# A change to a kernel

A Trainium2 kernel in raw Bass. Each change is traced through the code before it is run; then its result is given, and at the end why.

## The inputs

From the reference program:

~~~python
D_MODEL = 2048
BATCH = 1
SEQ = 256
DEPTH = 1
CHUNK = 64
EPS = 1e-6
NEG_INF = -1e30
D_MIX = D_MODEL
SSD_HEADS = 16
SSD_HEAD_DIM = (D_MIX // 2) // SSD_HEADS
D_SSD = SSD_HEADS * SSD_HEAD_DIM
SSD_GROUPS = 2
D_STATE = 128
CONV_WIDTH = 4
CONV_DIM = D_SSD + 2 * SSD_GROUPS * D_STATE
ATT_HEADS = 16
ATT_KV_HEADS = 2
ATT_HEAD_DIM = (D_MIX - D_SSD) // ATT_HEADS
D_ATT = ATT_HEADS * ATT_HEAD_DIM
D_KV = ATT_KV_HEADS * ATT_HEAD_DIM
WINDOW = 128
WINDOW_CHUNKS = WINDOW // CHUNK
IN_SPLITS = (D_SSD, D_SSD + CONV_DIM, D_SSD + CONV_DIM + SSD_HEADS,
             D_SSD + CONV_DIM + SSD_HEADS + D_ATT,
             D_SSD + CONV_DIM + SSD_HEADS + D_ATT + D_KV)
IN_PROJ_DIM = D_SSD + CONV_DIM + SSD_HEADS + D_ATT + 2 * D_KV
PEER_HEADS = 8
PEER_N_KEYS = 128
PEER_N_EXPERTS = PEER_N_KEYS * PEER_N_KEYS
PEER_QUERY_DIM = 256
PEER_HALF = PEER_QUERY_DIM // 2
PEER_TOPK = 16
PEER_TOKEN_BLOCK = 128
kernel_name = "hybrid_ssd_swa_sink_peer_block"
def setup_inputs(seed: int = 0) -> dict:
    key = jax.random.key(seed)
    ks = jax.random.split(key, 18)
    f32 = jnp.float32
    nl = DEPTH
    def nrm(k, shape, scale):
        return jax.random.normal(k, shape, f32) * scale
    def gain(k, shape):
        return 1.0 + 0.02 * jax.random.normal(k, shape, f32)
    dt0 = jnp.exp(jax.random.uniform(ks[5], (nl, SSD_HEADS), f32, math.log(1e-3), math.log(1e-1)))
    return {
        "x": nrm(ks[0], (BATCH, SEQ, D_MODEL), 1.0),
        "norm1_g": gain(ks[1], (nl, D_MODEL)),
        "w_in": nrm(ks[2], (nl, D_MODEL, IN_PROJ_DIM), D_MODEL ** -0.5),
        "conv_w": nrm(ks[3], (nl, CONV_WIDTH, CONV_DIM), CONV_WIDTH ** -0.5),
        "conv_b": nrm(ks[4], (nl, CONV_DIM), 0.02),
        "dt_bias": dt0 + jnp.log(-jnp.expm1(-dt0)),
        "a_log": jnp.log(jax.random.uniform(ks[6], (nl, SSD_HEADS), f32, 1.0, 16.0)),
        "d_skip": gain(ks[7], (nl, SSD_HEADS)),
        "ssd_norm_g": gain(ks[8], (nl, D_SSD)),
        "attn_sinks": nrm(ks[9], (nl, ATT_HEADS), 0.5),
        "attn_norm_g": gain(ks[10], (nl, D_ATT)),
        "w_out": nrm(ks[11], (nl, D_MIX, D_MODEL), D_MIX ** -0.5),
        "norm2_g": gain(ks[12], (nl, D_MODEL)),
        "peer_wq": nrm(ks[13], (nl, D_MODEL, PEER_HEADS * PEER_QUERY_DIM), D_MODEL ** -0.5),
        "peer_keys": nrm(ks[14], (nl, PEER_HEADS, 2, PEER_N_KEYS, PEER_HALF), PEER_HALF ** -0.5),
        "peer_u": nrm(ks[15], (nl, PEER_N_EXPERTS, D_MODEL), D_MODEL ** -0.5),
        "peer_v": nrm(ks[16], (nl, PEER_N_EXPERTS, D_MODEL), PEER_HEADS ** -0.5),
        "norm_f_g": gain(ks[17], (D_MODEL,)),
    }
def setup_inputs(seed=0):
    import zlib
    import numpy as np
    out = dict(_drawn_inputs(seed))
    spreads = {}
    factors = {'conv_b': 2.71,
     'd_skip': 18.557,
     'ssd_norm_g': 12.06,
     'attn_sinks': 8.0,
     'attn_norm_g': 11.344,
     'norm2_g': 10.62,
     'norm_f_g': 7.97}
    for name, (base, spread) in spreads.items():
        noise = np.random.default_rng([zlib.crc32(name.encode()), seed]).standard_normal(out[name].shape)
        drawn = base * np.exp(spread * noise) if base else spread * noise
        out[name] = __import__('jax').numpy.asarray(drawn.astype(out[name].dtype))
    for name, factor in factors.items():
        out[name] = (out[name] * factor).astype(out[name].dtype)
    return out
~~~

## The kernel

This version passes the check below. Parts that the changes do not touch are left out, as marked.

~~~python
from contextlib import ExitStack
import concourse.bass as bass
from concourse import mybir
F32 = mybir.dt.float32
F32R = mybir.dt.float32r
U32 = mybir.dt.uint32
ALU = mybir.AluOpType
ACT = mybir.ActivationFunctionType
AX = mybir.AxisListType.X
ds = bass.ds
P = 128
T = 256
D = 2048
KT = D // P
TB = T // P
SSD_HEADS, HEAD_DIM, GROUPS = 16, 64, 2
D_SSD = SSD_HEADS * HEAD_DIM
SSD_TILES = D_SSD // P
CONV_W = 4
CONV_TILES = SSD_TILES + 2 * GROUPS
PEER_HEADS, TOPK, N_KEYS = 8, 16, 128
# ... lines 22 to 26 left out
C_Z = C_Q + SSD_TILES
C_OUT = N_IN
C_WQ = C_OUT + KT
C_U = C_WQ + 2 * PEER_HEADS
# ... lines 31 to 37 stand in the diff
BATCH_CHUNKS = ROUTE_SPAN * BATCH_STEPS
BATCH = BATCH_STEPS * TOPK
ZERO_CHUNKS = 4
PIECE = 1024
H_PARTS = 4
RING = 4
# ... lines 44 to 54 left out
        self.eng, self.sem, self.n, self.here = eng, sem, 0, 0
# ... lines 56 to 67 left out
def build(nc, x_t, small, id_iota, w_in, w_out, w_q, keys, u_tab, v_tab, g_f, out):
    h_scratch = nc.dram_tensor("h_scratch", (P, KT * T), F32).ap()
    gate_scratch = nc.dram_tensor("gate_scratch", (N_KEYS, P, T), F32).ap()
    gate_cells = gate_scratch.rearrange("r c (t o) -> (r c t) o", o=1)
    with ExitStack() as ctx:
        def sb(stack, name, cols, dt=F32):
            return stack.enter_context(nc.sbuf_tensor(name, [P, cols], dt))
        def sem(name):
            return ctx.enter_context(nc.semaphore(name))
        raw = sb(ctx, "raw", RING * PIECE)
        high = sb(ctx, "high", RING * PIECE, F32R)
# ... lines 79 to 93 stand in the diff
        g_last = sb(ctx, "g_last", D)
        sb(ctx, "unused", KT * T - D)
        w_hi = sb(ctx, "w_hi", 2 * T, F32R)
        w_lo = sb(ctx, "w_lo", 2 * T, F32R)
# ... lines 98 to 103 stand in the diff
        QZ = XBC + CONV_TILES * T
        conv_in = view(CONV_IN, CONV_TILES * UP).rearrange("p (c u) -> p c u", u=UP)
        X_TOK = H_T
        x_tok = view(X_TOK, TB * D_SSD)
# ... lines 108 to 117 left out
        assert TAIL + 2 * BLK + 4 * T + 4 * SSD_HEADS <= N_KEYS * T
        cs_rows = view(SQ, SSD_HEADS * BLK)
        DT = SQ + SSD_HEADS * BLK
        dtv = [big[0:SSD_HEADS, DT + k * T:DT + (k + 1) * T] for k in range(6)]
        cs = big[0:SSD_HEADS, DT + 6 * T:DT + 6 * T + BLK]
        decay = big[0:SSD_HEADS, DT + 6 * T + BLK:DT + 6 * T + BLK + 1]
# ... lines 124 to 131 left out
        key_t = view(CONV_IN, 2 * PEER_HEADS * N_KEYS)
        SCORES = QZ
        q_t = [view(XBC + k * T, T) for k in range(2)]
# ... lines 135 to 150 left out
        assert ROUTE >= (ROUTE_CHUNKS + 8) * T and PICKS + 768 <= SCORES
        rs_v, rs_r = (view(XBC + (2 + 3 * k) * T, 3 * T) for k in range(2))
        h_sq = [view(XBC + (8 + k) * T, T) for k in range(2)]
        h_sum = view(XBC + 10 * T, T)
        rstd1 = view(TAIL + 2 * BLK + 3 * T + 4 * SSD_HEADS, T)
        def sm(name, lo=0, n=None):
            at, size = _small[name]
            return side[:, at + lo:at + lo + (size if n is None else n)]
# ... lines 159 to 164 stand in the diff
        x_in = [sem(f"x_in{k}") for k in range(4)]
        keys_in = sem("keys_in")
        raw_in = [sem(f"raw_in{k}") for k in range(RING)]
        hi_done = sem("hi_done")
        lo_done = sem("lo_done")
        used = sem("used")
        taken = sem("taken")
# ... lines 172 to 176 left out
        xh_ok = sem("xh_ok")
        xl_ok = sem("xl_ok")
        tile_ok = sem("tile_ok")
        tile_hi = sem("tile_hi")
        tile_lo = sem("tile_lo")
# ... lines 182 to 207 left out
        p_ok = sem("p_ok")
        pn_ok = sem("pn_ok")
        pt_ok = sem("pt_ok")
        pt_out = sem("pt_out")
# ... lines 212 to 217 stand in the diff
        soft_in = sem("soft_in")
        soft_exp = sem("soft_exp")
        picks_ok = sem("picks_ok")
        zeros_ok = sem("zeros_ok")
        cleared = sem("cleared")
# ... lines 223 to 235 left out
        def slot(t, s):
            return t[:, s * PIECE:(s + 1) * PIECE]
        block = ctx.enter_context(nc.Block())
        @block.sync
        def _(sp):
            def load(c, par, src):
                for half in range(2):
                    s = 2 * par + half
                    if not (isinstance(c, int) and c < 2):
                        sp.wait_ge(lo_done, 2 * c + half - 3)
                    sp.dma_start(slot(raw, s), src[:, half * PIECE:(half + 1) * PIECE]).then_inc(raw_in[s], 16)
            def load_all(tab, first, count, extra=None):
                with sp.Fori(0, count // 2) as i:
# ... lines 249 to 267 left out
            def clear(group):
                dst = gate_scratch[ds(ZERO_CHUNKS * group, ZERO_CHUNKS)].rearrange("r c t -> c r t")
                src = zeros.rearrange("p (o t) -> p o t", o=1).broadcast_to([P, ZERO_CHUNKS, T])
                sp.dma_start(dst, src).then_inc(cleared, 16)
# ... lines 272 to 274 left out
            sp.wait_ge(taken, C_WQ)
            sp.dma_start(h_scratch, h_sb).then_inc(h_saved, 16)
            load_all(u_tab, C_U, N_KEYS)
            def gate_load(e, par):
                sp.dma_start(gate_in[par], gate_scratch[e]).then_inc(gate_back[par], 16)
# ... lines 280 to 285 left out
            sp.wait_ge(used, 2 * C_V_TAB)
# ... lines 287 to 302 left out
            for tb in range(TB):
                for q in range(2):
                    sp.wait_ge(last_ok, 2 * tb + q + 1)
                    n = D // 2
                    sp.dma_start(out[tb * P:(tb + 1) * P, q * n:(q + 1) * n],
                                 big[:, (2 * tb + q) * n:(2 * tb + q + 1) * n]).then_inc(stored, 16)
            sp.wait_ge(stored, 16 * 2 * TB)
        @block.gpsimd
        def _(pool):
            pool.wait_ge(squared, 4)
            n, done = KT * T // 2, 0
            while n >= T:
                ins = nc.gpsimd.tensor_tensor(out=sq_sb[:, 0:n], in0=sq_sb[:, 0:n], in1=sq_sb[:, n:2 * n], op=ALU.add)
# ... lines 316 to 322 left out
            nc.gpsimd.tensor_tensor(
# ... lines 324 to 326 left out
                op=ALU.mult).then_inc(rows_ok, 1)
            pool.wait_ge(cleared, 16 * (N_KEYS // ZERO_CHUNKS))
            for r in range(ROUTE_STEPS):
# ... lines 330 to 333 left out
                for at in range(r * TOPK, (r + 1) * TOPK):
                    nc.gpsimd.indirect_dma_start(
                        out=gate_cells, out_offset=bass.IndirectOffsetOnAxis(ap=cells_sb[:, at:at + 1], axis=0),
                        in_=gates_sb[:, at:at + 1], in_offset=None, compute_op=ALU.add).then_inc(scattered[r], 16)
        @block.scalar
        def _(act):
            def cut_high(c, par):
                for half in range(2):
                    s = 2 * par + half
                    act.wait_ge(raw_in[s], 16 * ((c - par) // 2 + 1) if isinstance(c, int) else 8 * (c - par) + 16)
# ... lines 344 to 360 stand in the diff
                a, b = q * 4 * T, (q + 1) * 4 * T
                nc.scalar.activation(sq_sb[:, a:b], x_sb[:, a:b], ACT.Square).then_inc(squared, 1)
            cut_high(1, 1)
# ... lines 364 to 369 left out
            with act.Fori(0, CONV_TILES // 2) as i:
# ... lines 371 to 379 left out
            for b in range(4):
                act.wait_ge(tr_ok, b + 1)
                nc.scalar.activation(x_tok[:, b * 512:(b + 1) * 512], ps[:, 4 + b, :], ACT.Copy).then_inc(tok_ok, 1)
# ... lines 383 to 388 left out
            with act.Fori(0, SSD_TILES // 2) as i:
# ... lines 390 to 394 left out
            def take_pt(s, j):
                act.wait_ge(pt_ok, s + 1)
                nc.scalar.activation(prob_t[j], ps[:, 4:6, 0:BLK], ACT.Copy).then_inc(pt_out, 1)
            def take_o(s):
                act.wait_ge(o_ok, s + 1)
                nc.scalar.activation(big[:, ds(Y_T + SSD_TILES * T + s * T, T)], ps[:, 6, 0:T],
                                     ACT.Copy).then_inc(o_out, 1)
# ... lines 402 to 419 left out
            def square_y(q):
                a, b = q * 4 * T, (q + 1) * 4 * T
                nc.scalar.activation(sq_sb[:, a:b], y_sb[:, a:b], ACT.Square).then_inc(squared, 1)
            z_first = view(QZ + SSD_TILES * T, (SSD_TILES - 1) * T)
            z_last = view(QZ + (2 * SSD_TILES - 1) * T, T)
            def early_z():
                act.wait_ge(taken, C_OUT - 1)
                nc.scalar.activation(z_first, z_first, ACT.Silu).then_inc(z_ok, 1)
            act.wait_ge(y_out, SSD_HEADS)
            act.wait_ge(taken, C_Z)
            scale_q(0, 0)
            att_step(0, 0, True)
            with act.Fori(0, SSD_TILES // 2 - 1) as i:
# ... lines 433 to 437 left out
            act.wait_ge(taken, C_OUT)
# ... lines 439 to 445 left out
            act.wait_ge(mix_ok, 2)
            square_y(1)
            root(1, rs_v[:, 0:T], rs_r[:, 0:T])
# ... lines 449 to 459 stand in the diff
            for m in range(2):
                out_step(m, m)
            with act.Fori(1, KT // 2) as i:
                for j in range(2):
                    out_step(2 * i + j, j)
# ... lines 465 to 485 stand in the diff
                        expert_step(C_U + 2 * i + j, (C_U + j) % 2)
            def soften(b):
# ... lines 488 to 494 stand in the diff
                expert_pairs(done, BATCH_CHUNKS * (b + 1) + 2)
                done = BATCH_CHUNKS * (b + 1) + 2
                soften(b)
            expert_pairs(done, ROUTE_CHUNKS + 8)
            act.wait_ge(picks_ok, ROUTE_BATCHES)
            expert_pairs(ROUTE_CHUNKS + 8, N_KEYS - 2)
            def round_w(e, par):
                act.wait_ge(w_ok, e + 1)
                if not (isinstance(e, int) and e < 2):
                    act.wait_ge(used, 2 * (C_V_TAB + e - 2) + 2)
# ... lines 505 to 510 stand in the diff
                    e = 1 + 2 * i + j
                    par = (C_V_TAB + 1 + j) % 2
                    cut_high(C_V_TAB + e, par)
                    round_w(e, par)
            cut_high(C_END - 1, (C_END - 1) % 2)
            round_w(N_KEYS - 1, (C_END - 1) % 2)
            for tb in range(TB):
                act.wait_ge(sum_ok, tb + 1)
                acc = ps[:, 4 * tb:4 * tb + 4, :]
                nc.scalar.activation(big[:, 8192 + tb * D:8192 + (tb + 1) * D].rearrange("p (b n) -> p b n", b=4), acc,
                                     ACT.Square, accum_out=big[:, 16384 + 8 * tb:16385 + 8 * tb]).then_inc(last_sq, 1)
                act.wait_ge(last_var, tb + 1)
                s = 16384 + 8 * tb
                nc.scalar.activation(big[:, s + 2:s + 3], big[:, s + 1:s + 2], ACT.Sqrt).then_inc(last_root, 1)
        @block.vector
        def _(dve):
            own = Order(dve, dve_own)
            V = nc.vector
            def cut_low_piece(c, par, half):
                s = 2 * par + half
                dve.wait_ge(hi_done, 2 * c + half + 1)
                V.tensor_tensor(slot(low, s), slot(raw, s), slot(high, s).bitcast(F32),
                                ALU.subtract).then_inc(lo_done, 1)
            def cut_low(c, par):
                for half in range(2):
                    cut_low_piece(c, par, half)
            def newton(v, r):
# ... lines 538 to 540 left out
                own.step(V.scalar_tensor_tensor(out=t, in0=r, scalar=-0.5, in1=v, op0=ALU.mult, op1=ALU.mult))
                own.settle()
                own.step(V.tensor_tensor(t, t, r, ALU.mult))
                own.settle()
                own.step(V.scalar_tensor_tensor(out=r, in0=t, scalar=1.5, in1=r, op0=ALU.add, op1=ALU.mult))
                own.settle()
            def inverse_root(k, v, r, sums):
                dve.wait_ge(summed, k + 1)
                for bank, n, at, width in sums:
                    ins = V.tensor_scalar(v[:, at:at + n], ps[:, bank, 0:n], 1.0 / width, EPS, ALU.mult, ALU.add)
                ins.then_inc(var_ok, 1)
                dve.wait_ge(root_ok, k + 1)
# ... lines 553 to 561 stand in the diff
                        ins = scale_tile(kk)
                    ins.then_inc(xn_ok, 1)
                    if q:
                        low_part(q - 1)
# ... lines 566 to 568 left out
            def take(c, par, dst, r, rows=P):
                dve.wait_ge(used, 2 * c + 2)
                V.tensor_tensor(dst, ps[0:rows, par, 0:T], r[0:rows], ALU.mult).then_inc(taken, 1)
            V.memset(zeros, 0.0).then_inc(zeros_ok, 1)
            dve.wait_ge(small_in, 16)
            def gain_x(kk):
                if kk % 4 == 0:
                    dve.wait_ge(x_in[kk // 4], 16)
                a, b = kk * T, (kk + 1) * T
                return V.tensor_scalar(xn_sb[:, a:b], x_sb[:, a:b], sm("g1", kk, 1), None, ALU.mult)
            scale_and_cut(0, gain_x)
            cut_low(0, 0)
            V.memset(conv_in[:, :, 0:CONV_W - 1], 0.0).then_inc(pads_ok, 1)
            cut_low(1, 1)
            inverse_root(0, rs_v[:, 0:T], rstd1, [(7, T, 0, D)])
            take(0, 0, dtv[0], rstd1, rows=SSD_HEADS)
            h16 = SSD_HEADS
            dve.wait_ge(taken, 1)
            own.step(V.tensor_scalar(dtv[0], dtv[0], sm("dt_bias")[0:h16], None, ALU.add))
            own.step(V.memset(dtv[5], 1.0))
            own.settle()
            own.step(V.tensor_scalar(dtv[1], dtv[0], -1.0, None, ALU.mult))
# ... lines 591 to 617 left out
            V.tensor_tensor_scan(cs[:, T:BLK], dtv[5][:, 0:P], dtv[3][:, P:T], 0.0, ALU.mult,
                                 ALU.add).then_inc(cs_ok, 1)
            with dve.Fori(0, CONV_TILES // 2) as i:
                own.enter(i, 3 * 2)
                for j in range(2):
# ... lines 623 to 626 left out
                    dve.wait_ge(taken, c + 1)
                    wc, bc = _small["conv_w"][0], _small["conv_b"][0]
                    dst = big[:, ds(XBC + m * T, T)]
                    for w in range(CONV_W):
                        src = big[:, ds(CONV_IN + w + m * UP, T)]
# ... lines 632 to 646 left out
            for g in range(GROUPS):
                dve.wait_ge(cb_ok, g + 1)
                V.tensor_tensor(cb_m[g], ps[:, 2 + g, 0:BLK], sm("tri"), ALU.mult).then_inc(cbm_ok, 1)
            dve.wait_ge(small_t, 1)
            V.tensor_copy(tok_t, ps[:, 2, 0:4 * h16])
            V.tensor_copy(v_tok, ps[:, 3, 0:TB * P]).then_inc(small_t, 1)
# ... lines 653 to 673 left out
            def y_take(h, pair, p):
# ... lines 675 to 677 left out
                V.scalar_tensor_tensor(out=big[rows, ds(Y_T + pair * T, T)], in0=big[rows, ds(XBC + pair * T, T)],
                                       scalar=side[rows, ds(_small["d_skip"][0] + pair, 1)],
                                       in1=ps[rows, 4 + p, 0:T], op0=ALU.mult, op1=ALU.add).then_inc(y_out, 1)
# ... lines 681 to 699 left out
            def att_step(s, j, last=False):
# ... lines 701 to 711 left out
                four = lambda t: t.rearrange("p (b e) -> p b e", e=2)
# ... lines 713 to 716 left out
                V.tensor_tensor(four(snk), four(neg), sink2, ALU.add).then_inc(max_ok, 1)
                cut_low(c, (C_Z + j + 1) % 2)
                dve.wait_ge(p_ok, s + 1)
                own.step(V.tensor_tensor(den, den, snk, ALU.add))
# ... lines 721 to 723 left out
                for b, (lo, hi) in enumerate(((0, P), (P, BLK))):
                    part = prob[j][:, :, lo:hi]
                    ins = V.tensor_tensor(part, part, rec[:, 2 * b:2 * b + 2].rearrange(
                        "p (e o) -> p e o", o=1).broadcast_to([P, 2, hi - lo]), ALU.mult)
# ... lines 728 to 732 left out
                take(c - 1, (C_Z + j) % 2, big[:, ds(QZ + (SSD_TILES + s) * T, T)], rstd1)
            def gate_y(lo, hi):
                dve.wait_ge(z_ok, 1 if lo == 0 else 2)
                dve.wait_ge(y_out, SSD_HEADS)
                y = y_sb[:, lo * T:hi * T]
                V.tensor_tensor(y, y, view(QZ + (SSD_TILES + lo) * T, (hi - lo) * T), ALU.mult).then_inc(mix_ok, 1)
            with dve.Fori(0, SSD_TILES // 2 - 1) as i:
# ... lines 740 to 746 left out
            half = SSD_TILES // GROUPS
            def scale_y(kk):
                a, b, n = kk * T, (kk + 1) * T, min(kk // half, 2)
                return V.scalar_tensor_tensor(out=xn_sb[:, a:b], in0=y_sb[:, a:b], scalar=sm("g_mix", kk, 1),
                                              in1=rs_r[:, n * T:(n + 1) * T], op0=ALU.mult, op1=ALU.mult)
# ... lines 752 to 760 stand in the diff
                own.settle()
                own.step(V.tensor_tensor(h_sum, h_sum, h_sq[p], ALU.add))
            def out_step(m, j, first=False):
                c, par = C_OUT + m, (C_OUT + j) % 2
# ... lines 765 to 771 stand in the diff
                V.tensor_scalar(y_sb[:, ds(m * T, T)], h_sb[:, ds(m * T, T)],
                                side[:, ds(_small["g2"][0] + m, 1)], None, ALU.mult).then_inc(tile_ok, 1)
            own.step(V.memset(h_sum, 0.0))
            out_step(0, 0, True)
            out_step(1, 1)
            with dve.Fori(1, KT // 2) as i:
                own.enter(i - 1, 2)
                for j in range(2):
                    out_step(2 * i + j, j)
            own.leave(KT // 2 - 1)
# ... lines 782 to 788 stand in the diff
                dve.wait_ge(score_ok, m + 1)
                dst = view(SCORES, TB * 2 * PEER_HEADS * N_KEYS).rearrange("p (b m) -> p b m", b=TB)
                V.tensor_copy(dst[:, :, ds(m * N_KEYS, N_KEYS)],
# ... lines 792 to 800 stand in the diff
                    score_take(m - 1, 1 - j)
# ... lines 802 to 808 stand in the diff
                for j in range(2):
                    query_step(2 * i + j, j)
# ... lines 811 to 817 stand in the diff
            def best(src, spare, vals, idx, k):
                if k == 0:
                    own.step(V.max(vals[:, 0:8], src))
                elif k == 1:
                    own.step(V.max_index(idx[:, 0:8], vals[:, 0:8], src))
                    own.step(V.match_replace(spare, vals[:, 0:8], src, LOWEST))
                elif k == 2:
                    own.step(V.max(vals[:, 8:16], spare))
                else:
# ... lines 827 to 849 stand in the diff
                own.step(V.tensor_tensor(r_c.rearrange("p (a b) -> p a b", a=TOPK), va, vb, ALU.add))
                own.settle()
                for k in range(4):
# ... lines 853 to 861 stand in the diff
                own.settle()
                for s in range(2):
                    own.step(V.tensor_tensor(r_eq[s], iota16, r_ab[s].rearrange("p (k o) -> p k o", o=1).broadcast_to(
                        [P, TOPK, TOPK]), ALU.is_equal))
                own.settle()
# ... lines 867 to 877 stand in the diff
                    own.enter(i - lo, 2 * PER)
                    for rr in range(2):
                        route(i, rr)
                own.leave(hi - lo)
# ... lines 882 to 884 left out
            def center(b):
                cols = slice(b * BATCH, (b + 1) * BATCH)
                part = by_head(pick[2][:, cols])
                own.step(V.tensor_copy(r_top, part[:, :, 0:1].rearrange("p s k -> p (s k)")))
                own.step(V.scalar_tensor_tensor(out=pick[0][:, cols], in0=pick[0][:, cols], scalar=float(N_KEYS),
                                                in1=pick[1][:, cols], op0=ALU.mult, op1=ALU.add))
                own.settle()
                V.tensor_tensor(part, part, wide(r_top), ALU.subtract).then_inc(soft_in, 1)
            def share(b):
                cols = slice(b * BATCH, (b + 1) * BATCH)
                by_block = lambda t: t[:, cols].rearrange("p (h b k) -> p b h k", b=TB, k=TOPK)
                own.step(V.tensor_scalar(pick[1][:, cols], pick[0][:, cols], float(T), r_row, ALU.mult, ALU.add))
                own.settle()
                for tb in range(TB):
                    own.step(V.tensor_scalar(by_block(cells_sb)[:, tb], by_block(pick[1])[:, tb], float(tb * P), None, ALU.add))
                dve.wait_ge(soft_exp, b + 1)
                part = by_head(pick[2][:, cols])
                own.step(V.tensor_reduce(r_total, part, AX, ALU.add))
# ... lines 903 to 905 left out
                V.tensor_tensor(by_head(gates_sb[:, cols]), part, wide(r_total), ALU.mult).then_inc(picks_ok, 1)
            own.step(V.tensor_tensor(r_diag, ident, iota, ALU.mult))
            own.settle()
            own.step(V.tensor_reduce(r_row, r_diag, AX, ALU.add))
# ... lines 910 to 914 left out
                share(b - 1)
                route_pairs(pairs * b + 1, pairs * (b + 1))
            center(ROUTE_BATCHES - 1)
# ... lines 918 to 930 stand in the diff
                dve.wait_ge(wh_ok, e + 1)
                V.tensor_tensor(w_lo[:, par * T:(par + 1) * T], w_full[par], w_hi[:, par * T:(par + 1) * T].bitcast(F32),
                                ALU.subtract).then_inc(wl_ok, 1)
            weights(0, C_V_TAB % 2, lambda: None)
            def v_step(e, par):
                cut_low_piece(C_V_TAB + e, par, 0)
                weights(e, par, lambda: cut_low_piece(C_V_TAB + e, par, 1))
            with dve.Fori(0, N_KEYS // 2 - 1) as i:
                for j in range(2):
                    v_step(1 + 2 * i + j, (C_V_TAB + 1 + j) % 2)
            v_step(N_KEYS - 1, (C_END - 1) % 2)
            dve.wait_ge(gf_in, 16 * 2)
            for tb in range(TB):
                s = 16384 + 8 * tb
                dve.wait_ge(last_sq, tb + 1)
                V.tensor_scalar(big[:, s + 1:s + 2], big[:, s:s + 1], 1.0 / D, EPS, ALU.mult, ALU.add).then_inc(last_var, 1)
                dve.wait_ge(last_root, tb + 1)
                newton(big[:, s + 1:s + 2], big[:, s + 2:s + 3])
                for q in range(2):
                    n = D // 2
                    V.scalar_tensor_tensor(
                        out=big[:, (2 * tb + q) * n:(2 * tb + q + 1) * n].rearrange("p (b n) -> p b n", b=2),
                        in0=ps[:, 4 * tb + 2 * q:4 * tb + 2 * q + 2, :], scalar=big[:, s + 2:s + 3],
                        in1=g_last[:, q * n:(q + 1) * n].rearrange("p (b n) -> p b n", b=2),
                        op0=ALU.mult, op1=ALU.mult).then_inc(last_ok, 1)
# ... lines 956 to 966 stand in the diff
                    if ready:
# ... lines 968 to 974 stand in the diff
                        mm(acc, wh, a_lo, start=False, stop=False)
                        ins = mm(acc, wl, a_hi, start=False, stop=(kk == KT - 1))
# ... lines 977 to 982 stand in the diff
                             start=start and n == 0, stop=stop and n == len(tiles) - 1, skip_group_check=True)
                return ins
            product(0, 0, ready=(xl_ok, 2, 4))
# ... lines 986 to 988 left out
            for c in range(1, 3):
                product(c, c % 2)
            with pe.Fori(0, (C_Q - 3) // 2) as i:
                for j in range(2):
                    product(3 + 2 * i + j, (3 + j) % 2)
            pe.wait_ge(silu_ok, 1)
            tile = lambda n: view(XBC + n * T, T)
            for g in range(GROUPS):
                b_t, c_t = tile(SSD_TILES + g), tile(SSD_TILES + GROUPS + g)
                mm(ps[:, 2 + g, 0:T], b_t[:, 0:P], c_t, start=True, stop=True)
                mm(ps[:, 2 + g, T:BLK], b_t[:, P:T], c_t[:, P:T], start=True, stop=True).then_inc(cb_ok, 1)
            pe.wait_ge(silu_ok, 2)
            pe.wait_ge(consts_in, 16)
            for b in range(4):
                for n in range(4):
                    tb, ch = (4 * b + n) // SSD_TILES, (4 * b + n) % SSD_TILES
                    ins = nc.tensor.transpose(ps[:, 4 + b, n * P:(n + 1) * P], tile(ch)[:, tb * P:(tb + 1) * P], ident)
# ... lines 1006 to 1009 left out
            for n, rows in enumerate((cs[:, 0:P], cs[:, T:BLK], dtv[4][:, 0:P], dtv[4][:, P:T])):
                nc.tensor.transpose(ps[:, 2, n * h16:(n + 1) * h16], rows, ident[0:h16, 0:h16])
            pe.wait_ge(taken, C_V + 1)
            for tb in range(TB):
                ins = nc.tensor.transpose(ps[:, 3, tb * P:(tb + 1) * P], v_t[:, tb * P:(tb + 1) * P], ident)
# ... lines 1015 to 1018 left out
            def spread(h, p):
                if not (isinstance(h, int) and h < 2):
                    pe.wait_ge(seg_ok, h - 1)
                mm(ps[:, 2 + p, 0:BLK], sm("ones")[0:h16, :], cs_rows_at(h), start=True, stop=True).then_inc(bc_ok, 1)
            def cs_rows_at(h):
                return big[0:h16, ds(SQ + h * BLK, BLK)]
            def y_of(h, p):
# ... lines 1026 to 1028 left out
                dst = ps[p * HEAD_DIM:(p + 1) * HEAD_DIM, 4 + p, 0:T]
                mm(dst, xdt[p][:, 0:HEAD_DIM], m_sb[p][:, 0:T], start=True, stop=True)
                mm(dst[:, P:T], xdt[p][:, HEAD_DIM:P], m_sb[p][:, T:BLK], start=False, stop=True,
                   skip_group_check=True).then_inc(y_ok, 1)
# ... lines 1033 to 1047 left out
            def logits(s, j):
                pe.wait_ge(q_ok, s + 1)
                for e in range(2):
                    rows = slice(e * HEAD_DIM, (e + 1) * HEAD_DIM)
                    q, kk = q_in[j][rows], k_t[rows]
# ... lines 1053 to 1062 left out
            def mix_v(s, j):
                pe.wait_ge(pt_out, s + 1)
                for e in range(2):
                    dst = ps[e * HEAD_DIM:(e + 1) * HEAD_DIM, 6, :]
# ... lines 1067 to 1070 left out
                    ins = mm(dst[:, P:T], v[1], pt[:, T:BLK], start=False, stop=True)
                ins.then_inc(o_ok, 1)
            def att_step(s, j, first=False):
                if first:
                    logits(s, j)
                    product(C_Z + s, (C_Z + j) % 2)
                else:
                    turn(s - 1, 1 - j)
                    logits(s, j)
                    product(C_Z + s, (C_Z + j) % 2, lambda: (late_o(s), mix_v(s - 1, 1 - j)))
            def late_o(s):
                if not (isinstance(s, int) and s < 2):
# ... lines 1083 to 1085 left out
            with pe.Fori(1, SSD_TILES // 2) as i:
# ... lines 1087 to 1091 left out
            half = SSD_TILES // GROUPS
            pe.wait_ge(squared, 5)
            sum_tiles(7, 0, range(half), sq_sb).then_inc(summed, 1)
            pe.wait_ge(squared, 6)
            sum_tiles(2, 0, range(2 * half, 3 * half), sq_sb, stop=False)
            pe.wait_ge(squared, 7)
            sum_tiles(2, 0, range(3 * half, KT), sq_sb, start=False)
            pe.wait_ge(squared, 8)
            sum_tiles(3, 0, range(half, 2 * half), sq_sb).then_inc(summed, 1)
            product(C_OUT, C_OUT % 2, ready=(xl_ok, 6, 8))
            product(C_OUT + 1, (C_OUT + 1) % 2)
# ... lines 1103 to 1115 stand in the diff
                    ins = mm(ps[:, 2 + j, tb * N_KEYS:(tb + 1) * N_KEYS], q_t[j][:, tb * P:(tb + 1) * P],
# ... lines 1117 to 1136 stand in the diff
                at = par * T + tb * P
                wh, wl = w_hi[:, at:at + P], w_lo[:, at:at + P]
                vh = [high[:, s * PIECE + n * 512:s * PIECE + (n + 1) * 512] for n in range(2)]
                vl = [low[:, s * PIECE + n * 512:s * PIECE + (n + 1) * 512] for n in range(2)]
                acc = [ps[:, 4 * tb + 2 * hf + n, :] for n in range(2)]
                for n in range(2):
                    mm(acc[n], wh, vh[n], start=start, stop=False, skip_group_check=True)
                for n in range(2):
                    mm(acc[n], wh, vl[n], start=False, stop=False, skip_group_check=True)
                for n in range(2):
                    ins = mm(acc[n], wl, vh[n], start=False, stop=stop, skip_group_check=True)
                return ins
            def expert_rows(e, par, start=False):
                c = C_V_TAB + e
                pe.wait_ge(wl_ok, e + 1)
                for hf in range(2):
                    pe.wait_ge(lo_done, 2 * c + hf + 1)
                    for tb in range(TB):
                        ins = row_products(par, hf, tb, start=start)
                    ins.then_inc(used, 1)
            for j in range(2):
                expert_rows(j, (C_V_TAB + j) % 2, start=(j == 0))
            with pe.Fori(1, N_KEYS // 2 - 1) as i:
                for j in range(2):
                    expert_rows(2 * i + j, (C_V_TAB + j) % 2)
            expert_rows(N_KEYS - 2, (C_END - 2) % 2)
            pe.wait_ge(h_in, 16 * H_PARTS)
            e, par = N_KEYS - 1, (C_END - 1) % 2
            pe.wait_ge(wl_ok, N_KEYS)
            pe.wait_ge(lo_done, 2 * C_END)
            for tb in range(TB):
                for k in range(KT):
                    mm(ps[:, 4 * tb + k // 4, (k % 4) * P:(k % 4 + 1) * P],
                       h_back[:, k * T + tb * P:k * T + (tb + 1) * P], ident, start=False, stop=False,
                       skip_group_check=True)
# ... lines 1172 to 1241 left out
~~~

## The check

Each version is built for the chip and then run in the instruction-level simulator with its race detector on. The run must end, and the outputs must be finite and agree with the reference within bounds. A version can fail by a data race, a semaphore race, a deadlock, NaN or inf, wrong values, a read of memory that it has not written, or a refusal by the build. The simulator fills memory that was never written with NaN and refuses most reads of bytes that still belong to an earlier tile.

## Change 1, to the kernel above

~~~diff
--- before.py
+++ after.py
@@ -31,7 +31,7 @@
 C_V_TAB = C_U + N_KEYS
 C_END = C_V_TAB + N_KEYS
 ROUTE_STEPS = TB * PEER_HEADS
-ROUTE_SPAN = 3
+ROUTE_SPAN = 4
 ROUTE_CHUNKS = ROUTE_SPAN * ROUTE_STEPS
 ROUTE_BATCHES = 4
 BATCH_STEPS = ROUTE_STEPS // ROUTE_BATCHES
@@ -79,15 +79,13 @@
         low = sb(ctx, "low", RING * PIECE, F32R)
         with ExitStack() as front:
             sb(front, "front_part", SQ)
-            act2_hi = sb(front, "act2_hi", KT * T, F32R)
-            act2_lo = sb(front, "act2_lo", KT * T, F32R)
+            act2 = sb(front, "act2", KT * 2 * T, F32R)
         big = sb(ctx, "big", N_KEYS * T)
         side = sb(ctx, "side", 1536)
         consts = sb(ctx, "consts", 2 * P)
         ident, iota = consts[:, 0:P], consts[:, P:2 * P]
         with ExitStack() as early:
-            act_hi = sb(early, "act_hi", KT * T, F32R)
-            act_lo = sb(early, "act_lo", KT * T, F32R)
+            act1 = sb(early, "act1", KT * 2 * T, F32R)
             gates_sb = sb(early, "gates_sb", ROUTE_STEPS * TOPK)
             cells_sb = sb(early, "cells_sb", ROUTE_STEPS * TOPK, U32)
         h_back = sb(ctx, "h_back", KT * T)
@@ -98,6 +96,14 @@
         ps = ctx.enter_context(nc.psum_tensor("ps", [P, 8, 512], F32))
         def view(at, cols):
             return big[:, at:at + cols]
+        def hi_of(t, k):
+            return t[:, ds(k * 2 * T, T)]
+        def lo_of(t, k):
+            return t[:, ds(k * 2 * T + T, T)]
+        def quarter(t, q, part):
+            return t.rearrange("p (k s t) -> p k s t", s=2, t=T)[:, 4 * q:4 * q + 4, part, :]
+        def four(t, q):
+            return t[:, q * 4 * T:(q + 1) * 4 * T].rearrange("p (k t) -> p k t", t=T)
         x_sb, h_sb, y_sb, sq_sb, xn_sb = (view(a, KT * T) for a in (X_T, H_T, Y_T, SQ, XN))
         UP = CONV_W - 1 + T + 1
         CONV_IN, XBC = 20480, 20480 + CONV_TILES * UP
@@ -159,6 +165,7 @@
         zeros = side[:, SMALL:SMALL + T]
         assert SMALL + T <= 6 * T
         gate_in = [side[:, (2 + k) * T:(3 + k) * T] for k in range(2)]
+        half_t = gate_in
         w_full = [side[:, (4 + k) * T:(5 + k) * T] for k in range(2)]
         small_in = sem("small_in")
         consts_in = sem("consts_in")
@@ -212,6 +219,9 @@
         o_ok = sem("o_ok")
         o_out = sem("o_out")
         mix_ok = sem("mix_ok")
+        half_ok = sem("half_ok")
+        gelu_ok = sem("gelu_ok")
+        query_ok = sem("query_ok")
         score_ok = sem("score_ok")
         score_out = sem("score_out")
         h_saved = sem("h_saved")
@@ -344,17 +354,16 @@
                     if not (isinstance(c, int) and c < 2):
                         act.wait_ge(used, 2 * c + half - 3)
                     nc.scalar.activation(slot(high, s), slot(raw, s), ACT.Copy).then_inc(hi_done, 1)
-            def take(c, par, dst, func):
+            def take_half(c, par, dst):
                 act.wait_ge(used, 2 * c + 2)
-                nc.scalar.activation(dst, ps[:, par, 0:T], func).then_inc(taken, 1)
+                nc.scalar.activation(dst, ps[:, par, T:2 * T], ACT.Copy).then_inc(half_ok, 1)
             def root(k, v, r):
                 act.wait_ge(var_ok, k + 1)
                 nc.scalar.activation(r, v, ACT.Sqrt).then_inc(root_ok, 1)
             def round_norm(k):
                 for q in range(4):
                     act.wait_ge(xn_ok, 4 * k + q + 1)
-                    a, b = q * 4 * T, (q + 1) * 4 * T
-                    nc.scalar.activation(act_hi[:, a:b], xn_sb[:, a:b], ACT.Copy).then_inc(xh_ok, 1)
+                    nc.scalar.activation(quarter(act1, q, 0), four(xn_sb, q), ACT.Copy).then_inc(xh_ok, 1)
             round_norm(0)
             cut_high(0, 0)
             for q in range(4):
@@ -449,11 +458,11 @@
             root(2, rs_v[:, T:], rs_r[:, T:])
             round_norm(1)
             def round_tile(m, dst, src):
-                nc.scalar.activation(dst[:, ds(m * T, T)], src[:, ds(m * T, T)], ACT.Copy).then_inc(tile_hi, 1)
+                nc.scalar.activation(hi_of(dst, m), src[:, ds(m * T, T)], ACT.Copy).then_inc(tile_hi, 1)
             def out_step(m, j):
                 cut_high(C_OUT + m + 1, (C_OUT + j + 1) % 2)
                 act.wait_ge(tile_ok, m + 1)
-                round_tile(m, act2_hi, y_sb)
+                round_tile(m, act2, y_sb)
                 if not (isinstance(m, int) and m < 2):
                     act.wait_ge(tile_lo, m - 1)
                 nc.scalar.activation(h_sq[j], h_sb[:, ds(m * T, T)], ACT.Square).then_inc(h_squared, 1)
@@ -465,21 +474,31 @@
             cut_high(C_WQ + 1, (C_WQ + 1) % 2)
             root(3, rs_v[:, 0:T], rs_r[:, 0:T])
             def query_step(m, j):
+                if not (isinstance(m, int) and m < 2):
+                    act.wait_ge(score_ok, m - 1)
+                take_half(C_WQ + m, (C_WQ + j) % 2, q_t[j])
                 if not (isinstance(m, int) and m > KT - 3):
                     cut_high(C_WQ + m + 2, (C_WQ + j) % 2)
                 act.wait_ge(tile_ok, KT + m + 1)
-                round_tile(m, act_hi, y_sb)
-            with act.Fori(0, KT // 2 - 1) as i:
+                round_tile(m, act1, y_sb)
+            for m in range(2):
+                query_step(m, m)
+            with act.Fori(1, KT // 2 - 1) as i:
                 for j in range(2):
                     query_step(2 * i + j, j)
             cut_high(C_U, C_U % 2)
             for m in range(KT - 2, KT):
                 query_step(m, m % 2)
             act.wait_ge(taken, C_U)
-            def expert_step(c, par):
+            def gelu(c):
+                act.wait_ge(taken, c + 1)
+                cell = big[:, ds((c - C_U) * T, T)]
+                nc.scalar.activation(cell, cell, ACT.Gelu).then_inc(gelu_ok, 1)
+            def expert_step(c, par, first=False):
                 cut_high(c + 1, 1 - par)
-                at = (c - C_U) * T
-                take(c, par, big[:, ds(at, T)], ACT.Gelu)
+                if not first:
+                    gelu(c - 1)
+                take_half(c, par, half_t[par])
             def expert_pairs(lo, hi):
                 with act.Fori(lo // 2, hi // 2) as i:
                     for j in range(2):
@@ -488,7 +507,8 @@
                 act.wait_ge(soft_in, b + 1)
                 part = pick[2][:, b * BATCH:(b + 1) * BATCH]
                 nc.scalar.activation(part, part, ACT.Exp).then_inc(soft_exp, 1)
-            expert_pairs(0, 2)
+            expert_step(C_U, C_U % 2, True)
+            expert_step(C_U + 1, (C_U + 1) % 2)
             act.wait_ge(h_saved, 16)
             done = 2
             for b in range(ROUTE_BATCHES):
@@ -505,6 +525,7 @@
                 nc.scalar.activation(w_hi[:, par * T:(par + 1) * T], w_full[par], ACT.Copy).then_inc(wh_ok, 1)
             expert_step(C_V_TAB - 2, C_V_TAB % 2)
             expert_step(C_V_TAB - 1, (C_V_TAB + 1) % 2)
+            gelu(C_V_TAB - 1)
             round_w(0, C_V_TAB % 2)
             with act.Fori(0, N_KEYS // 2 - 1) as i:
                 for j in range(2):
@@ -553,9 +574,8 @@
                 newton(v, r)
             def scale_and_cut(k, scale_tile, after_first=None):
                 def low_part(q):
-                    a, b = q * 4 * T, (q + 1) * 4 * T
                     dve.wait_ge(xh_ok, 4 * k + q + 1)
-                    V.tensor_tensor(act_lo[:, a:b], xn_sb[:, a:b], act_hi[:, a:b].bitcast(F32),
+                    V.tensor_tensor(quarter(act1, q, 1), four(xn_sb, q), quarter(act1.bitcast(F32), q, 0),
                                     ALU.subtract).then_inc(xl_ok, 1)
                 for q in range(4):
                     for kk in range(4 * q, 4 * q + 4):
@@ -752,9 +772,9 @@
             inverse_root(1, rs_v[:, 0:T], rs_r[:, 0:T], [(7, T, 0, D_SSD // GROUPS)])
             scale_and_cut(1, scale_y, lambda: inverse_root(
                 2, rs_v[:, T:], rs_r[:, T:], [(3, T, 0, D_SSD // GROUPS), (2, T, T, D - D_SSD)]))
-            def tile_low(m, k, hi, lo):
+            def tile_low(m, k, dst):
                 dve.wait_ge(tile_hi, k + 1)
-                V.tensor_tensor(lo[:, ds(m * T, T)], y_sb[:, ds(m * T, T)], hi[:, ds(m * T, T)].bitcast(F32),
+                V.tensor_tensor(lo_of(dst, m), y_sb[:, ds(m * T, T)], hi_of(dst, m).bitcast(F32),
                                 ALU.subtract).then_inc(tile_lo, 1)
             def add_square(m, p):
                 dve.wait_ge(h_squared, m + 1)
@@ -765,7 +785,7 @@
                 cut_low(c + 1, 1 - par)
                 if not first:
                     add_square(m - 1, 1 - j)
-                    tile_low(m - 1, m - 1, act2_hi, act2_lo)
+                    tile_low(m - 1, m - 1, act2)
                 dve.wait_ge(used, 2 * c + 2)
                 V.tensor_tensor(h_sb[:, ds(m * T, T)], ps[:, par, 0:T], x_sb[:, ds(m * T, T)], ALU.add).then_inc(taken, 1)
                 dve.wait_ge(taken, c + 1)
@@ -782,7 +802,7 @@
             dve.wait_ge(h_squared, KT)
             own.settle()
             V.tensor_tensor(h_sum, h_sum, h_sq[1], ALU.add).then_inc(h_summed, 1)
-            tile_low(KT - 1, KT - 1, act2_hi, act2_lo)
+            tile_low(KT - 1, KT - 1, act2)
             cut_low(C_WQ + 1, (C_WQ + 1) % 2)
             inverse_root(3, rs_v[:, 0:T], rs_r[:, 0:T], [(7, T, 0, D)])
             def score_take(m, j):
@@ -792,9 +812,10 @@
                               ps[:, 2 + j, 0:TB * N_KEYS].rearrange("p (b n) -> p b n", b=TB)).then_inc(score_out, 1)
             def query_step(m, j):
                 start = isinstance(m, int)
-                if not (start and m < 2):
-                    dve.wait_ge(score_ok, m - 1)
-                take(C_WQ + m, (C_WQ + j) % 2, q_t[j], rs_r[:, 0:T])
+                dve.wait_ge(half_ok, m + 1)
+                V.tensor_tensor(q_t[j], ps[:, (C_WQ + j) % 2, 0:T], q_t[j], ALU.add).then_inc(taken, 1)
+                dve.wait_ge(taken, C_WQ + m + 1)
+                V.tensor_tensor(q_t[j], q_t[j], rs_r[:, 0:T], ALU.mult).then_inc(query_ok, 1)
                 if not (start and m > KT - 2):
                     cut_low(C_WQ + m + 2, (C_WQ + j) % 2)
                 if not (start and m == 0):
@@ -802,7 +823,7 @@
                 y = y_sb[:, ds(m * T, T)]
                 V.tensor_tensor(y, y, rs_r[:, 0:T], ALU.mult).then_inc(tile_ok, 1)
                 if not (start and m == 0):
-                    tile_low(m - 1, KT + m - 1, act_hi, act_lo)
+                    tile_low(m - 1, KT + m - 1, act1)
             for m in range(2):
                 query_step(m, m)
             with dve.Fori(1, KT // 2 - 1) as i:
@@ -811,7 +832,8 @@
             for m in range(KT - 2, KT):
                 query_step(m, m % 2)
             score_take(KT - 1, 1)
-            tile_low(KT - 1, 2 * KT - 1, act_hi, act_lo)
+            tile_low(KT - 1, 2 * KT - 1, act1)
+            cut_low(C_U + 1, (C_U + 1) % 2)
             dve.wait_ge(score_out, 2 * PEER_HEADS)
             dve.wait_ge(consts_in, 16)
             iota16 = iota[:, 0:TOPK].rearrange("p (o a) -> p o a", o=1).broadcast_to([P, TOPK, TOPK])
@@ -827,23 +849,28 @@
                     own.step(V.max_index(idx[:, 8:16], vals[:, 8:16], spare))
             def met():
                 V.memset(r_mark, 0.0)
+            def add_halves(e, par):
+                dve.wait_ge(half_ok, 2 * PEER_HEADS + e + 1)
+                V.tensor_tensor(big[:, ds(e * T, T)], ps[:, par, 0:T], half_t[par], ALU.add).then_inc(taken, 1)
             PER = 27
             def route(i, rr):
                 r = 2 * i + rr
                 scores = SCORES + (rr * PEER_HEADS + i) * 2 * N_KEYS
                 def cut(n):
-                    k = ROUTE_SPAN * rr + 1 + n // 2
+                    k = ROUTE_SPAN * rr + 2 + n // 2
                     cut_low_piece(C_U + 2 * ROUTE_SPAN * i + k, (C_U + k) % 2, n % 2)
+                    if n % 2:
+                        add_halves(2 * ROUTE_SPAN * i + k - 2, (C_U + k) % 2)
                 own.step(V.tensor_copy(r_s.rearrange("p s n -> p (s n)"), big[:, ds(scores, 2 * N_KEYS)]))
                 own.settle()
                 for k in range(4):
                     met()
                     for s in range(2):
                         best(r_s[:, s], r_s2[:, s], r_v[:, s * TOPK:(s + 1) * TOPK], r_ix[:, s * TOPK:(s + 1) * TOPK], k)
-                    if k == 1:
-                        cut(0)
+                    if k < 3:
+                        cut(k)
                     own.settle()
-                cut(1)
+                cut(3)
                 own.step(V.tensor_copy(r_ixf, r_ix))
                 va = r_v[:, 0:TOPK].rearrange("p (a o) -> p a o", o=1).broadcast_to([P, TOPK, TOPK])
                 vb = r_v[:, TOPK:2 * TOPK].rearrange("p (o b) -> p o b", o=1).broadcast_to([P, TOPK, TOPK])
@@ -853,9 +880,9 @@
                     met()
                     best(r_c, r_c2, r_tv, r_tp, k)
                     if k == 1:
-                        cut(2)
+                        cut(4)
                     own.settle()
-                cut(3)
+                cut(5)
                 own.step(V.tensor_scalar(r_ab[0], r_tp, 4, None, ALU.logical_shift_right))
                 own.step(V.tensor_scalar(r_ab[1], r_tp, TOPK - 1, None, ALU.bitwise_and))
                 own.step(V.tensor_copy(big[:, ds(PICKS + 512 + r * TOPK, TOPK)], r_tv))
@@ -867,11 +894,11 @@
                 for s in range(2):
                     own.step(V.tensor_tensor(r_eq[s], r_eq[s], r_ixf[:, s * TOPK:(s + 1) * TOPK].rearrange(
                         "p (o a) -> p o a", o=1).broadcast_to([P, TOPK, TOPK]), ALU.mult))
-                cut(4)
+                cut(6)
                 own.settle()
                 for s in range(2):
                     own.step(V.tensor_reduce(big[:, ds(PICKS + s * 256 + r * TOPK, TOPK)], r_eq[s], AX, ALU.add))
-                cut(5)
+                cut(7)
                 own.settle()
             def route_pairs(lo, hi):
                 with dve.Fori(lo, hi) as i:
@@ -918,13 +945,17 @@
             def cut_pairs(lo, hi):
                 with dve.Fori(lo // 2, hi // 2) as i:
                     for j in range(2):
-                        cut_low(C_U + 1 + 2 * i + j, (C_U + 1 + j) % 2)
+                        cut_low(C_U + 2 + 2 * i + j, (C_U + j) % 2)
+                        add_halves(2 * i + j, (C_U + j) % 2)
             cut_pairs(ROUTE_CHUNKS, ROUTE_CHUNKS + 4)
             share(ROUTE_BATCHES - 1)
-            cut_pairs(ROUTE_CHUNKS + 4, N_KEYS)
+            cut_pairs(ROUTE_CHUNKS + 4, N_KEYS - 2)
+            cut_low(C_V_TAB, C_V_TAB % 2)
+            for e in range(N_KEYS - 2, N_KEYS):
+                add_halves(e, (C_U + e) % 2)
             def weights(e, par, between):
                 dve.wait_ge(gate_back[par], 8 * (e + 2 - (par - C_V_TAB) % 2))
-                dve.wait_ge(taken, C_U + 1 + e)
+                dve.wait_ge(gelu_ok, e + 1)
                 gelu = big[:, ds(e * T, T)]
                 V.tensor_tensor(w_full[par], gelu, gate_in[par], ALU.mult).then_inc(w_ok, 1)
                 between()
@@ -956,11 +987,10 @@
         @block.tensor
         def _(pe):
             mm = nc.tensor.matmul
-            def product(c, par, midway=None, ins_hi=None, ins_lo=None, ready=None):
+            def product(c, par, midway=None, ready=None):
                 if not (isinstance(c, int) and c < 2):
                     pe.wait_ge(taken, c - 1)
                 acc = ps[:, par, 0:T]
-                src_hi, src_lo = (act_hi, act_lo) if ins_hi is None else (ins_hi, ins_lo)
                 for half in range(2):
                     s = 2 * par + half
                     pe.wait_ge(lo_done, 2 * c + half + 1)
@@ -968,7 +998,7 @@
                         pe.wait_ge(ready[0], ready[1 + half])
                     for k in range(8):
                         kk = 8 * half + k
-                        a_hi, a_lo = src_hi[:, kk * T:(kk + 1) * T], src_lo[:, kk * T:(kk + 1) * T]
+                        a_hi, a_lo = hi_of(act1, kk), lo_of(act1, kk)
                         wh = high[:, s * PIECE + k * P:s * PIECE + (k + 1) * P]
                         wl = low[:, s * PIECE + k * P:s * PIECE + (k + 1) * P]
                         mm(acc, wh, a_hi, start=(kk == 0), stop=False)
@@ -977,6 +1007,25 @@
                     ins.then_inc(used, 1)
                     if midway and half == 0:
                         midway()
+            def paired(c, par, ins, ready=None):
+                pe.wait_ge(taken, c - 1)
+                acc = ps[:, par, :]
+                for half in range(2):
+                    s = 2 * par + half
+                    pe.wait_ge(lo_done, 2 * c + half + 1)
+                    if ready:
+                        pe.wait_ge(ready[0], ready[1 + half])
+                    for k in range(8):
+                        kk = 8 * half + k
+                        both = ins[:, kk * 2 * T:(kk + 1) * 2 * T]
+                        wh = high[:, s * PIECE + k * P:s * PIECE + (k + 1) * P]
+                        wl = low[:, s * PIECE + k * P:s * PIECE + (k + 1) * P]
+                        if kk < KT - 1:
+                            mm(acc, wh, both, start=(kk == 0), stop=False, skip_group_check=True)
+                        ins_mm = mm(acc[:, 0:T], wl, hi_of(ins, kk), start=False, stop=False, skip_group_check=True)
+                        if kk == KT - 1:
+                            ins_mm = mm(acc, wh, both, start=False, stop=True, skip_group_check=True)
+                    ins_mm.then_inc(used, 1)
             def sum_tiles(bank, lo, tiles, src, start=True, stop=True):
                 for n, t in enumerate(tiles):
                     ins = mm(ps[:, bank, lo:lo + T], sm("ones"), src[:, t * T:(t + 1) * T],
@@ -1103,13 +1152,12 @@
             with pe.Fori(1, KT // 2) as i:
                 for j in range(2):
                     product(C_OUT + 2 * i + j, (C_OUT + j) % 2)
-            query = dict(ins_hi=act2_hi, ins_lo=act2_lo)
-            product(C_WQ, C_WQ % 2, ready=(tile_lo, KT // 2, KT), **query)
+            paired(C_WQ, C_WQ % 2, act2, ready=(tile_lo, KT // 2, KT))
             pe.wait_ge(h_summed, 1)
             sum_tiles(7, 0, [0], h_sum).then_inc(summed, 1)
             pe.wait_ge(keys_in, 16)
             def scores(m, j):
-                pe.wait_ge(taken, C_WQ + 1 + m)
+                pe.wait_ge(query_ok, m + 1)
                 if not (isinstance(m, int) and m < 2):
                     pe.wait_ge(score_out, m - 1)
                 for tb in range(TB):
@@ -1117,20 +1165,20 @@
                              big[:, ds(CONV_IN + m * N_KEYS, N_KEYS)], start=True, stop=True)
                 ins.then_inc(score_ok, 1)
             for j in range(2):
-                product(C_WQ + 1 + j, (C_WQ + 1 + j) % 2, **query)
+                paired(C_WQ + 1 + j, (C_WQ + 1 + j) % 2, act2)
                 scores(j, j)
             with pe.Fori(1, PEER_HEADS - 1) as i:
                 for j in range(2):
-                    product(C_WQ + 1 + 2 * i + j, (C_WQ + 1 + j) % 2, **query)
+                    paired(C_WQ + 1 + 2 * i + j, (C_WQ + 1 + j) % 2, act2)
                     scores(2 * i + j, j)
-            product(C_U - 1, (C_U - 1) % 2, **query)
+            paired(C_U - 1, (C_U - 1) % 2, act2)
             scores(2 * PEER_HEADS - 2, 0)
             scores(2 * PEER_HEADS - 1, 1)
-            product(C_U, C_U % 2, ready=(tile_lo, KT + KT // 2, 2 * KT))
-            product(C_U + 1, (C_U + 1) % 2)
+            paired(C_U, C_U % 2, act1, ready=(tile_lo, KT + KT // 2, 2 * KT))
+            paired(C_U + 1, (C_U + 1) % 2, act1)
             with pe.Fori(1, N_KEYS // 2) as i:
                 for j in range(2):
-                    product(C_U + 2 * i + j, (C_U + j) % 2)
+                    paired(C_U + 2 * i + j, (C_U + j) % 2, act1)
             pe.wait_ge(taken, C_V_TAB)
             def row_products(par, hf, tb, start=False, stop=False):
                 s = 2 * par + hf
~~~

### Trace

1. The diff, in order.
 - `ROUTE_SPAN` 3 to 4: `ROUTE_CHUNKS` = 64, `BATCH_CHUNKS` = 16.
 - `act2`, `act1`: high and low tiles interleaved, 8192 columns each.
 - Helpers `hi_of`, `lo_of`, `quarter`, `four`.
 - `half_t = gate_in`: `side` columns 512 to 1023.
 - Semaphores `half_ok`, `gelu_ok`, `query_ok`.
 - ACT: `take_half` (PSUM banks 0/1, columns T:2T, to `q_t` or `half_t`), reworked `query_step`, `gelu`, `expert_step`.
 - DVE: `quarter` operands, `tile_low`, `query_step`, `cut_low(C_U + 1)`, `add_halves`, new `cut` numbering, `cut_pairs`, `weights` on `gelu_ok`.
 - PE: `product` reads `act1`; `paired` serves `C_WQ` through the experts; `scores` waits `query_ok`.
 - SP has no hunk.

2. Space. Each allocation replaces two of 4096 columns by one of 8192, so nothing grows. `assert ROUTE >= (ROUTE_CHUNKS + 8) * T` now asks 18432 instead of 14336; the definition of `ROUTE` is left out, so this stays open.

3. Is `paired` arithmetically right? For kk = 0, `mm(acc, wh, both, start=True)` writes 512 fp32 columns, one whole 2 KiB bank, which is the limit the Trainium skill's PSUM page gives. `wl` times high then adds into columns 0:T. At kk = 15 the order swaps and `wh` times both closes the bank. Columns 0:T hold wh·hi + wl·hi, and T:2T hold wh·lo; their sum is the former product. There is one start per bank and group, so no other group's bits are cleared midway. This closes.

4. Bank reuse. `paired(c)` waits `taken >= c - 1`, which covers chunk c-2. `taken` is raised by the DVE add after `half_ok`, and `half_ok` follows the ACT read, so both readers precede the next start. ACT and DVE read the same bank, but DVE waits `half_ok` first. Chunk c-1, which DVE reads before ACT reads chunk c, lies in the other bank. No collision.

5. Query loop. m = 0: `take_half` fills `q_t[0]`, `half_ok` = 1, the DVE add raises `taken`, DVE waits it before the multiply, and `query_ok` = 1 releases `scores(0)`. m = 2: ACT waits `score_ok >= 1`, so `scores(0)` has read `q_t[0]`. `scores(0)` follows `paired(C_WQ + 1)` and precedes `paired(C_WQ + 2)`, so no cycle. m = 14: `cut_high(C_U)` precedes `take_half` and waits for its load and for PE's use of chunk `C_WQ + 14`, whose low part DVE cut at m = 12. m = 15 cuts nothing on DVE. This closes.

6. Interleaved `act2` over `big`. Tile m now lies at SQ + 512m. PE read `sq_sb` before `summed`, and DVE waited that. ACT writes tile m after `tile_ok`, which follows `used` of `C_OUT`, which follows `xl_ok` 8, so `xn_sb` readers are done. `query_step` rewrites `act1` only after the `C_OUT` products are used. Closed as far as the printed offsets allow.

7. Expert loop. Does ACT waiting for DVE and DVE for ACT close a ring? Before the route, DVE cuts `C_U + 1`, whose high part comes from `expert_step(C_U)`.
 - First trip, i = 0, rr = 0: n = 0,1 give k = 2, cutting `C_U + 2`, then `add_halves(0)`. ACT's `expert_step(C_U + 1)` does `cut_high(C_U + 2)` before `gelu(C_U)`, so DVE is fed before ACT waits on `taken`.
 - Middle: ACT's first batch ends at e = 17, which needs add 16; `center(0)` only signals. `share(b - 1)` precedes `route_pairs(pairs * b + 1, ...)`; the lines before `share(b - 1)` are left out.
 - Last route, i = 7, rr = 1: k = 9, cut 65, add 63. `cut_pairs(64, 68)` adds 64 to 67, `cut_pairs(68, 126)` adds 68 to 125, and adds 126 and 127 follow `cut_low(C_V_TAB)`. ACT cuts `C_V_TAB` high in step 127 before `gelu` of 126. Counts agree: `half_ok` reaches 16 + 128. No ring in printed lines.

8. `half_t` within the expert loop. ACT rewrites `half_t[par]` for e after `gelu` of e-1, which waits `taken` for e-1 and hence for the older e-2 that read this slot. This closes.

9. Cells. DVE now writes cell e, whose `half_ok` for e >= 2 comes after ACT's `h_saved` wait, so `h_sb` is safe. `gelu` rewrites the cell after `taken`, and `weights` waits `gelu_ok >= e + 1`. This closes.

10. `half_t` is also `gate_in`, the target of `sp.dma_start(gate_in[par], gate_scratch[e])`. What holds gate load 0 or 1 until `add_halves(126)` and `add_halves(127)` have read the slots, and until ACT has written them? Previously `gate_in` had no ACT or DVE use in the expert phase, and no SP wait was added. The printed SP waits ahead of the output stores are on `lo_done` in `load`, `taken >= C_WQ`, and `sp.wait_ge(used, 2 * C_V_TAB)`.

11. Test each. Loading `C_V_TAB + 1` waits `lo_done` for chunk `C_U + 127`, and DVE cuts that before `add_halves(125)`. Loading `C_V_TAB + 2` waits the low part of `C_V_TAB`, cut just before adds 126 and 127. A load of `C_V_TAB + 3` cannot be required first: it needs `C_V_TAB + 1` cut, which follows `weights(0)`, which needs gate load 0. `used = 2 * C_V_TAB` says PE finished chunk 127; that chunk waited `taken >= C_V_TAB - 2`, so only add 125 is implied. `take_half` of 127 even starts after that `used`. The scatter completions depend on `picks_ok` and `cleared`, both met long before e = 126.

12. So by every printed wait, the DMA into `gate_in[0]` and `gate_in[1]` is unordered with ACT's last two `take_half` writes and the DVE reads of them. Lines 280 to 285 of SP are left out; only a wait there on `taken` or the like would order it, and the former code had no need of one. `weights(0)` waits `gate_back` only for its own read.

13. `zeros` also lies in `side` from `SMALL`; the clear DMAs read it, and ACT waits no `cleared`. `SMALL` is left out, so any overlap with 512 to 1023 stays undecided.

14. Forecast: the strongest fault is the shared `half_t`/`gate_in` slot at the expert-to-value turn, unordered on any schedule in the printed lines. It would show as a data race before any wrong value. The `ROUTE` assertion and the `zeros` overlap are only possible.

Verdict before the run: it fails with a data race (chance of passing: 27 in 100).

### Result

The version failed with a data race.

~~~text
RaceCondition: Single-core race (core 0)
WRITE(side) without proper synchronization with prior op READ(side) which is DVE instruction #1597, but this WRITE is only synchronized with DVE instructions through #1596. The current op is SDMA packets on HWDGE queue of SP (qSPDynamicHW) engines 0,1,2,3,4,5,6,7,8,9,10,11,12,13,14,15 (#427 on engine 0).
Prior Instruction I-5355 : DVE TensorTensor out=[dt.float32@big_set:R[DVE_tmp_5362][[32768, 128], [1, 256]]] in=[dt.float32@ps_set:[[4096, 128], [1, 256]], dt.float32@side_set+512:[[1536, 128], [1, 256]]] op=AluOpType.add  update:S[taken]++1
Current Instruction I-336 :  SP DMACopy out=[dt.float32@side_set+512:[[1536, 128], [1, 256]]] in=[dt.float32@gate_scratch_set+32768:[[256, 128], [1, 256]]] queue=qSPDynamicHW mode=Copy oob_is_err=True cce_op=AluOpType.bypass single_packet=False ant_dge_precooked=True  update:S[gate_back0]+=16
~~~

## Trying a fix

Steps 10 to 12 found this. The DMA writes `side` from column 512, `gate_in[0]`, from `gate_scratch` offset 32768, so e = 1; the DVE add #1597 reads `half_t[0]` there. Private columns suit better than an SP wait, which likely deadlocks: adds 126 and 127 follow `cut_low(C_V_TAB)`.

~~~diff
--- before.py
+++ after.py
@@ -89,4 +89,5 @@
             gates_sb = sb(early, "gates_sb", ROUTE_STEPS * TOPK)
             cells_sb = sb(early, "cells_sb", ROUTE_STEPS * TOPK, U32)
+            half_sb = sb(early, "half_sb", 2 * T)
         h_back = sb(ctx, "h_back", KT * T)
         g_last = sb(ctx, "g_last", D)
@@ -166,5 +167,5 @@
         assert SMALL + T <= 6 * T
         gate_in = [side[:, (2 + k) * T:(3 + k) * T] for k in range(2)]
-        half_t = gate_in
+        half_t = [half_sb[:, k * T:(k + 1) * T] for k in range(2)]
         w_full = [side[:, (4 + k) * T:(5 + k) * T] for k in range(2)]
         small_in = sem("small_in")
~~~

The early part grows from 8704 to 9216 columns, exactly the end of `w_lo`, so the total stays. `half_sb` shares bytes with `w_lo` alone, whose first write waits `wh_ok`, hence `gelu(C_V_TAB - 1)` and every add. Gate loads no longer touch the halves, and no wait is added. The route has apparently run already; what remains is a fault hidden in the last expert chunks or the value phase, which seems unlikely. Chance of passing: 88 in 100.

The patched version passed the check.

The run confirms that separate columns remove the race and that no later fault fails this check; the patched version was not run on a chip. The patch cures the fault and adds no wait. `half_sb` takes 512 columns that only `w_lo` used, so it gives up neither overlap nor any part of the change. That an SP wait would deadlock was a guess at left-out SP lines, and stays untested.

## Why change 1 failed

The deciding rule comes from the check's race report: a write must be ordered after the earlier read itself, and here the ordering stops one DVE instruction short. The Trainium skill (DMA page) agrees that a DMA's order comes from semaphore waits.

Before the change `take` wrote Gelu from PSUM straight to `big`, so the early gate loads met no reader in the expert phase. A chip could be harmed: the DMA can replace a half before the add reads it, or a later `take_half` can overwrite the gates (not run).

The trace in hindsight. Steps 10 to 12 decided it. Step 12 names a later pair than the one reported: "ACT's last two `take_half` writes and the DVE reads of them". The reported add has a register-held output address, so it is a loop trip, with e at most 125; the adds of 126 and 127 have fixed addresses. Step 11's arithmetic on `used` holds, but this DMA is not behind that wait, since the add is unordered.

Step 12 leaned on left-out SP lines; the result settles that they do not order this gate load after this add. Step 2's `ROUTE` doubt is settled, because the build ran. Step 13's overlap at 512 to 1023 stays undecided, but no longer matters for the halves: the patched version moves `half_t` out of `side`.

To carry over. When a scratch tile is aliased to a DMA's landing buffer, check that the DMA is ordered after the scratch's last reader: the issuing queue waits on a semaphore raised by that reader, or by something that is itself ordered after it. A semaphore raised by the instruction just before that reader does not cover it.
